# A change to a kernel

A Trainium2 kernel in Tile for eight cores. Each change is traced through the code before it is run; then its result is given, and at the end why.

## The inputs

From the reference program:

~~~python
D_MODEL = 1024
BATCH = 1
SEQ = 512
DEPTH = 2
POOL_WIDTH = D_MODEL // 4
FOURIER_WIDTH = D_MODEL // 4
ATTN_WIDTH = D_MODEL // 2
POOL_WINDOWS = (2, 4, 8, 16)
N_POOL_GROUPS = len(POOL_WINDOWS)
POOL_GROUP_DIM = POOL_WIDTH // N_POOL_GROUPS
N_FOURIER_GROUPS = 4
FOURIER_GROUP_DIM = FOURIER_WIDTH // N_FOURIER_GROUPS
ATTN_HEADS = 4
ATTN_HEAD_DIM = ATTN_WIDTH // (2 * ATTN_HEADS)
ATTN_V_DIM = 2 * ATTN_HEAD_DIM
Q_BLOCK = 128
D_FF = 2816
IN_COLS = POOL_WIDTH + FOURIER_WIDTH + 3 * ATTN_WIDTH
NORM_EPS = 1e-6
kernel_name = "hybrid_pool_fourier_diffattn_macaron_encoder"
_drawn_inputs = setup_float32
def setup_float32(seed: int = 0) -> dict:
    key = jax.random.key(0)
    ks = jax.random.split(key, 24)
    f32 = jnp.float32
    def nrm(k, shape, fan_in):
        return jax.random.normal(k, shape, f32) * (fan_in ** -0.5)
    def gain(k, shape):
        return 1.0 + 0.05 * jax.random.normal(k, shape, f32)
    return {
        "x": jax.random.normal(ks[0], (BATCH, SEQ, D_MODEL), f32),
        "ffn1_norm": gain(ks[1], (DEPTH, D_MODEL)),
        "ffn1_w_gate": nrm(ks[2], (DEPTH, D_MODEL, D_FF), D_MODEL),
        "ffn1_w_up": nrm(ks[3], (DEPTH, D_MODEL, D_FF), D_MODEL),
        "ffn1_w_down": nrm(ks[4], (DEPTH, D_FF, D_MODEL), D_FF),
        "mix_norm": gain(ks[5], (DEPTH, D_MODEL)),
        "w_in": nrm(ks[6], (DEPTH, D_MODEL, IN_COLS), D_MODEL),
        "pool_w": nrm(ks[7], (DEPTH, N_POOL_GROUPS, POOL_GROUP_DIM, POOL_GROUP_DIM), POOL_GROUP_DIM),
        "pool_scale": gain(ks[8], (DEPTH, POOL_WIDTH)),
        "fourier_w": nrm(ks[9], (DEPTH, FOURIER_WIDTH, FOURIER_WIDTH), FOURIER_WIDTH),
        "lam_q1": 0.1 * jax.random.normal(ks[10], (DEPTH, ATTN_HEAD_DIM), f32),
        "lam_k1": 0.1 * jax.random.normal(ks[11], (DEPTH, ATTN_HEAD_DIM), f32),
        "lam_q2": 0.1 * jax.random.normal(ks[12], (DEPTH, ATTN_HEAD_DIM), f32),
        "lam_k2": 0.1 * jax.random.normal(ks[13], (DEPTH, ATTN_HEAD_DIM), f32),
        "attn_head_norm": gain(ks[14], (DEPTH, ATTN_WIDTH)),
        "w_out": nrm(ks[15], (DEPTH, D_MODEL, D_MODEL), D_MODEL),
        "ffn2_norm": gain(ks[16], (DEPTH, D_MODEL)),
        "ffn2_w_gate": nrm(ks[17], (DEPTH, D_MODEL, D_FF), D_MODEL),
        "ffn2_w_up": nrm(ks[18], (DEPTH, D_MODEL, D_FF), D_MODEL),
        "ffn2_w_down": nrm(ks[19], (DEPTH, D_FF, D_MODEL), D_FF),
        "final_norm": gain(ks[20], (D_MODEL,)),
    }
def setup_float32(seed=0):
    import zlib
    import numpy as np
    out = dict(_drawn_inputs(seed))
    spreads = {}
    factors = {'lam_k1': 2.683}
    for name, (base, spread) in spreads.items():
        noise = np.random.default_rng([zlib.crc32(name.encode()), seed]).standard_normal(out[name].shape)
        drawn = base * np.exp(spread * noise) if base else spread * noise
        out[name] = __import__('jax').numpy.asarray(drawn.astype(out[name].dtype))
    for name, factor in factors.items():
        out[name] = (out[name] * factor).astype(out[name].dtype)
    return out
def setup_inputs():
    return {k: jnp.asarray(v).astype(jnp.bfloat16) for k, v in setup_float32(0).items()}
~~~

## The kernel

This version passes the check below. Parts that the changes do not touch are left out, as marked.

~~~python
import math
import ml_dtypes
import numpy as np
import concourse.bass as bass
from concourse import mybir
F32 = mybir.dt.float32
BF = mybir.dt.bfloat16
I32 = mybir.dt.int32
AF = mybir.ActivationFunctionType
OP = mybir.AluOpType
ET = mybir.EngineType
GROUPS = [list(range(8))]
EPS = 1e-6
# ... lines 14 to 27 left out
def _tables():
# ... lines 29 to 53 left out
    win = -np.abs(p[:, None] - y[None, :]).astype(np.float32)
# ... lines 55 to 65 left out
def kernel(tc, ins, outs):
    nc = tc.nc
    PE, ACT, DVE, SP = nc.tensor, nc.scalar, nc.vector, nc.sync
# ... lines 69 to 77 left out
    with contextlib.ExitStack() as st:
        cpool = st.enter_context(tc.sbuf_pool(name="const", bufs=1))
        wpool = st.enter_context(tc.sbuf_pool(name="work", bufs=2))
        psum = st.enter_context(tc.psum_pool(name="psum", bufs=1))
        st.enter_context(tc.manual_schedule(engines={ET.PE, ET.Activation, ET.DVE, ET.Pool, ET.SP}))
        def big(shape, dt=F32):
            return psum.tile(shape, dt, name="big", tag="big", bufs=4)
        def aux(shape, dt=F32):
            return psum.tile(shape, dt, name="aux", tag="aux", bufs=1)
        def ssum(shape, dt=F32):
            return psum.tile(shape, dt, name="ss", tag="ss", bufs=1)
        def gated(dma, on):
            if on is not None:
                tc.add_manual_dep(
                    dma.ins, on.ins.name,
# ... lines 93 to 95 left out
        x2 = ins["x"][0] if len(ins["x"].shape) == 3 else ins["x"]
        xo = cpool.tile([32, 2, 1024], BF, name="xo")
        ident = cpool.tile([128, 384], BF, name="ident")
        rows0 = cpool.tile([8, 128], BF, name="rows0")
        rows = cpool.tile([60, 128], BF, name="rows")
        dum = cpool.tile([1, 2], F32, name="dum")
        DVE.memset(dum[:], 0.0)
        def warm_table(func):
            ACT.activation(dum[:, 1:2], dum[:, 0:1], func)
        ACT.dma_start(out=ident[:], in_=t_id[:, :])
        SP.dma_start(out=xo[:, 0, :], in_=x2[bass.ds(rank * 32, 32), :])
        ACT.dma_start(out=rows0[:], in_=ins["ffn1_norm"][0].rearrange("(k p) -> k p", p=128))
        SP.dma_start(out=xo[:, 1, :], in_=x2[bass.ds(rank * 32 + 256, 32), :])
        nc.gpsimd.memset(rows[:], 0.0)
        warm_table(AF.Silu)
        I1 = ident[:, 0:128]
        I05 = ident[:, 128:256]
        ONES = ident[:, 256:384]
        def load_rows():
            for l in range(2):
                for i, nm in enumerate(("ffn1_norm", "mix_norm", "ffn2_norm")):
                    SP.dma_start(out=rows[l * 24 + i * 8 : l * 24 + i * 8 + 8, :], in_=ins[nm][l].rearrange("(k p) -> k p", p=128))
            SP.dma_start(out=rows[48:56, :], in_=ins["final_norm"][:].rearrange("(k p) -> k p", p=128))
            SP.dma_start(out=rows[56:58, :], in_=ins["attn_head_norm"][:, bass.ds(head * 128, 128)])
            SP.dma_start(out=rows[58:60, 0:64], in_=ins["pool_scale"][:, bass.ds(head * 64, 64)])
        wg, wu, wd = {}, {}, {}
        def ffn_loads(l, f):
            wg[l, f] = cpool.tile([128, 8, 352], BF, name=f"wg{l}{f}", tag=f"wg{f}")
            wu[l, f] = cpool.tile([128, 8, 352], BF, name=f"wu{l}{f}", tag=f"wu{f}")
            wd[l, f] = cpool.tile([128, 3, 1024], BF, name=f"wd{l}{f}", tag=f"wd{f}")
            g = ins[f"ffn{f}_w_gate"][l].rearrange("(k p) c -> p k c", p=128)
            u = ins[f"ffn{f}_w_up"][l].rearrange("(k p) c -> p k c", p=128)
            d = ins[f"ffn{f}_w_down"][l]
            out = []
            for k in (0, 4):
                out.append(lambda on, k=k: gated(SP.dma_start(out=wg[l, f][:, k : k + 4, :], in_=g[:, k : k + 4, :]), on))
                out.append(lambda on, k=k: gated(SP.dma_start(out=wu[l, f][:, k : k + 4, :], in_=u[:, k : k + 4, :]), on))
            out.append(lambda on: gated(SP.dma_start(out=wd[l, f][:, 0:2, :], in_=d[0:256, :].rearrange("(k p) c -> p k c", p=128)), on))
# ... lines 134 to 140 stand in the diff
            win[l] = cpool.tile([128, 8, 448], BF, name=f"win{l}", tag="win")
            woa[l] = cpool.tile([128, 1024], BF, name=f"woa{l}", tag="woa")
            wop[l] = cpool.tile([64, 1024], BF, name=f"wop{l}", tag="wop")
            wof[l] = cpool.tile([128, 2, 1024], BF, name=f"wof{l}", tag="wof")
            fw[l] = cpool.tile([64, 256], BF, name=f"fw{l}", tag="fw")
            pw[l] = cpool.tile([32, 64], BF, name=f"pw{l}", tag="pw")
        def mix_loads(l):
            mix_alloc(l)
            W = ins["w_in"][l].rearrange("(k p) c -> p k c", p=128)
            WO = ins["w_out"][l]
            out = []
            for o, base, n, mul in ((128, 1024, 128, head), (0, 512, 128, head), (256, 1536, 128, head)):
                out.append(lambda on, o=o, base=base, n=n, mul=mul: gated(
                    SP.dma_start(out=win[l][:, :, o : o + n], in_=W[:, :, bass.ds(mul * n + base, n)]), on))
            def small(on):
                gated(SP.dma_start(out=win[l][:, :, 384:416], in_=W[:, :, bass.ds(rank * 32, 32)]), on)
                gated(SP.dma_start(out=win[l][:, :, 416:448], in_=W[:, :, bass.ds(rank * 32 + 256, 32)]), on)
            out.append(small)
            def wo(on):
                gated(SP.dma_start(out=fw[l][:], in_=ins["fourier_w"][l][bass.ds(head * 64, 64), :]), on)
                gated(SP.dma_start(out=pw[l][:], in_=ins["pool_w"][l].rearrange("g c d -> (g c) d")[bass.ds(rank * 32, 32), :]), on)
                gated(SP.dma_start(out=wof[l][:], in_=WO[256:512, :].rearrange("(k p) c -> p k c", p=128)), on)
            out.append(wo)
            def wo2(on):
                gated(SP.dma_start(out=wop[l][:], in_=WO[bass.ds(head * 64, 64), :]), on)
                gated(SP.dma_start(out=woa[l][:], in_=WO[bass.ds(head * 128 + 512, 128), :]), on)
            out.append(wo2)
            return out
        dft = cpool.tile([128, 2, 4, 512], BF, name="dft")
        pmat = cpool.tile([128, 4, 512], BF, name="pmat")
        csm = cpool.tile([64, 64], BF, name="csm")
        bias = cpool.tile([128, 2, 512], F32, name="bias")
        sel = cpool.tile([128, 256], BF, name="sel")
        def ld_small(on):
            gated(SP.dma_start(out=csm[:], in_=t_csm[bass.ds(qh * 64, 64), :]), on)
            gated(SP.dma_start(out=sel[:], in_=t_sel[bass.ds(qh * 128, 128), :]), on)
        def ld_bias(on):
            for h in range(2):
                gated(SP.dma_start(out=bias[:, h, :], in_=t_bias[bass.ds(head * 128, 128), bass.ds((384 - 256 * h) - qh * 128, 512)]), on)
        def ld_dft(on, i):
            gated(SP.dma_start(out=dft[:, i], in_=t_dft[:, i * 2048 : (i + 1) * 2048].rearrange("p (k t) -> p k t", k=4)), on)
        def ld_pool(on):
            gated(SP.dma_start(out=pmat[:], in_=t_pool[bass.ds(head * 128, 128), :].rearrange("p (k t) -> p k t", k=4)), on)
        res = [psum.tile([128, 8, 32], F32, name=f"res{h}", bufs=1) for h in range(2)]
        for h in range(2):
            for d in range(8):
                PE.matmul(res[h][:, d, :], xo[:, h, d * 128 : (d + 1) * 128], I1[0:32, 0:32],
                          start=(d == 0), stop=(d == 7), skip_group_check=True)
        gcol = cpool.tile([128, 60], F32, name="gcol")
        gcol0 = cpool.tile([128, 8], F32, name="gcol0")
        tp0 = ssum([128, 8], BF)
        PE.transpose(tp0[:], rows0[:], I1[0:8, 0:8])
        DVE.tensor_copy(gcol0[:], tp0[:])
        def gains():
            tp = aux([128, 60], BF)
            PE.transpose(tp[:], rows[:], I1[0:60, 0:60])
            DVE.tensor_copy(gcol[:], tp[:])
        hT = [cpool.tile([128, 8, 8, 32], BF, name=f"hT{h}") for h in range(2)]
        recv = [cpool.tile([128, 8, 256], BF, name=f"recv{h}") for h in range(2)]
        send = [cpool.tile([128, 8, 8, 32], BF, name=f"send{h}") for h in range(2)]
        class Coll:
            def __init__(self, outap, h):
                self.cm = tc.collective(replica_groups=GROUPS, shared_outs=[outap], sems=1, stream=h)
                self.outap = outap
                self.cc = self.cm.__enter__()
            def fire(self, in_ap, **kw):
                inc = self.cc.remote_dma_broadcast_einops(self.outap, in_ap, remote_sem=self.cc.sems[0], **kw)
                self.cc.wait_inc(self.cc.sems[0], inc, acquire=[self.outap])
                self.cm.__exit__(None, None, None)
        def flat(t):
            return t.rearrange("p a b c -> p a (b c)")
        state = {"coll": None}
        def open_a2a(h):
            state["coll"] = Coll(recv[h][:], h)
        def fire_a2a(h):
            state["coll"].fire(flat(send[h][:]), rearrange="R p S f -> S p R f")
        def open_ag(h):
            state["coll"] = Coll(flat(hT[h][:]), h)
        def reduce_in(h, scale_ap):
            def go():
                for r in range(8):
# ... lines 222 to 232 stand in the diff
            else:
                DVE.tensor_tensor(out=b, in0=y, in1=y, op=OP.mult)
                DVE.tensor_tensor(out=a, in0=b, in1=v, op=OP.mult)
# ... lines 236 to 247 stand in the diff
                ss = ssum([128, 32])
                for d in range(8):
                    PE.matmul(ss[:], ONES, box["sq"][:, d, :], start=(d == 0), stop=(d == 7))
# ... lines 251 to 259 stand in the diff
            ev["n"] += 1
# ... lines 261 to 281 stand in the diff
                box = {}
                def part(which, k0):
                    def go():
                        if "pg" not in box:
# ... lines 286 to 297 stand in the diff
                def go():
                    if j not in pos:
                        pos[j] = (aux if j == 0 else big)([128, 2, 256])
                    po = pos[j]
                    for i in range(2):
                        d = 2 * j + i
                        for ft in fts:
                            K = 128 if ft < 2 else 96
                            MM(po[:, i, :], wd[l, f][:K, ft, d * 128 : (d + 1) * 128], act[:K, ft, :],
                               start=(ft == 0 and i == 0), stop=(ft == 2 and i == 1), skip_group_check=True)
                    if 2 not in fts:
# ... lines 309 to 319 stand in the diff
            units += [down(0, (0, 1)), down(1, (0, 1)), down(0, (2,)), down(1, (2,)), down(2, (0, 1, 2)), down(3, (0, 1, 2))]
            return units
        def run(units, inserts):
            for i, u in enumerate(units):
                for fn in inserts.get(i, ()):
                    fn()
                u()
            for i in sorted(inserts):
                if i >= len(units):
                    for fn in inserts[i]:
                        fn()
        def paced(loads, positions, inserts):
            for fn, p in zip(loads, positions):
                inserts.setdefault(p, []).append(lambda fn=fn: fn(last["mm"]))
        def chain_inserts(h, sc, gc, at=(6, 7, 8)):
            p1, p2, _ = norm_pieces(h, gc)
            return {at[0]: [reduce_in(h, sc), p1], at[1]: [], at[2]: [p2]}
        lamt = cpool.tile([2, 258], F32, name="lamt")
        lv = cpool.tile([2, 4, 64], BF, name="lv")
        nlam = [cpool.tile([128, 1], F32, name=f"nlam{l}") for l in range(2)]
        w2 = [cpool.tile([96, 1024], BF, name=f"w2{l}") for l in range(2)]
        hns = cpool.tile([128, 2], F32, name="hns")
        def lam_setup():
            ACT.dma_start(out=lamt[:], in_=t_lam[:, :])
            for i, nm in enumerate(("lam_q1", "lam_k1", "lam_q2", "lam_k2")):
                ACT.dma_start(out=lv[:, i, :], in_=ins[nm][:, :])
        lsum = cpool.tile([2, 4], F32, name="lsum")
        def lam_exp():
            for i in range(2):
                lp = wpool.tile([2, 64], F32, name="lp")
                DVE.tensor_tensor(out=lp[:], in0=lv[:, 2 * i, :], in1=lv[:, 2 * i + 1, :], op=OP.mult)
                DVE.tensor_reduce(out=lsum[:, i : i + 1], in_=lp[:], axis=mybir.AxisListType.X, op=OP.add)
            ACT.activation(lsum[:, 2:4], lsum[:, 0:2], AF.Exp)
            DVE.tensor_tensor(out=lsum[:, 0:1], in0=lsum[:, 2:3], in1=lsum[:, 3:4], op=OP.subtract)
            DVE.tensor_tensor(out=lsum[:, 1:2], in0=lsum[:, 0:1], in1=lamt[:, 256:257], op=OP.add)
            for l in range(2):
                lam_init = 0.8 - 0.6 * math.exp(-0.3 * l)
                DVE.tensor_scalar(out=hns[:, l : l + 1], in0=gcol[:, 56 + l : 57 + l], scalar1=0.375 * (1.0 - lam_init), scalar2=None, op0=OP.mult)
        def lam_spread():
            for l in range(2):
                pl = big([128, 1])
                PE.matmul(pl[:], lamt[:, l * 128 : (l + 1) * 128], lsum[:, 1:2], start=True, stop=True)
                DVE.tensor_copy(nlam[l][:], pl[:])
        pts = cpool.tile([64, 32], BF, name="pts")
        mts = cpool.tile([128, 2, 64], BF, name="mts")
        def prep_a(l):
            pt = big([64, 32], BF)
            PE.transpose(pt[:], pw[l][:], I1[0:32, 0:32])
            mt = big([128, 2, 64])
            for k in range(2):
                PE.matmul(mt[:, k, :], fw[l][:, k * 128 : (k + 1) * 128], csm[:], start=True, stop=True)
            DVE.tensor_scalar(out=pts[:], in0=pt[:], scalar1=gcol[0:64, 58 + l : 59 + l], scalar2=None, op0=OP.mult)
            DVE.tensor_copy(mts[:], mt[:])
        def prep_b(l):
            for n in range(2):
                pg = big([96, 512])
                for k in range(2):
                    PE.matmul(pg[0:64, :], mts[:, k, :], wof[l][:, k, n * 512 : (n + 1) * 512], start=(k == 0), stop=(k == 1))
                PE.matmul(pg[64:96, :], pts[:], wop[l][:, n * 512 : (n + 1) * 512], start=True, stop=True)
                ACT.activation(w2[l][:, n * 512 : (n + 1) * 512], pg[:], AF.Copy)
        kT = cpool.tile([128, 512], BF, name="kT")
        qT = cpool.tile([128, 2, 128], BF, name="qT")
        vu = cpool.tile([128, 4, 192], BF, name="vu")
        zT = cpool.tile([96, 512], BF, name="zT")
        oT = [cpool.tile([128, 256], BF, name=f"oT{h}") for h in range(2)]
        ppid = PE.partition_id()
        def mixer(l):
            warm_table(AF.Exp)
            hcs, S, pr, st_ = {}, {}, {}, {}
            zb = {}
            def win_k(h):
                pk = big([128, 256])
                for k in range(8):
                    MM(pk[:], win[l][:, k, 128:256], hT[h][:, :, k, :], start=(k == 0), stop=(k == 7))
                ACT.activation(kT[:, h * 256 : (h + 1) * 256], pk[:], AF.Copy)
            def win_c(h):
                hc = wpool.tile([128, 8, 256], BF, name="hc")
                DVE.tensor_copy(hc[:].rearrange("p k (r i) -> p k r i", r=8), hT[h][:].rearrange("p r k i -> p k r i"))
                hcs[h] = hc
            def win_q(h):
                pq = big([128, 128])
# ... lines 401 to 412 stand in the diff
                z = zb["z"]
                for a, lo, m in ((0, 160, dft[:, 0]), (32, 160, dft[:, 1]), (64, 128, pmat)):
                    for t in range(t0, t1):
                        MM(z[a : a + 32, :], vu[:, t, lo : lo + 32], m[:, t, :], start=(t == 0), stop=(t == 3), skip_group_check=True)
                if t1 == 4:
                    ACT.activation(zT[:], z[:], AF.Copy)
            def score(h):
                for j in range(2):
                    s = big([128, 512])
                    MM(s[:], qT[64 * j : 64 * j + 64, h, :], kT[64 * j : 64 * j + 64, :], start=True, stop=True)
                    S[h, j] = s
            def smax(h, j):
                if j == 0:
                    st_[h] = wpool.tile([128, 8], F32, name="stt")
                stt = st_[h]
                sb = wpool.tile([128, 512], F32, name=f"sb{j}")
                DVE.tensor_tensor_reduce(out=sb[:], in0=S[h, j][:], in1=bias[:, h, :], scale=-1.0, scalar=3.0e38,
                                         op0=OP.add, op1=OP.min, accum_out=stt[:, j : j + 1])
# ... lines 431 to 449 stand in the diff
                    pr["o"] = ssum([128, 2, 128])
                o = pr["o"][:, h, :]
                for t in range(4):
                    MM(o, pr[h, "T"][:, t, :], vu[:, t, 0:128], start=(t == 0), stop=(t == 3), skip_group_check=True)
            def onorm(h):
# ... lines 455 to 465 stand in the diff
                MM(ot[:], pr[h, "n"][:], sel[:], start=True, stop=True)
                ACT.activation(oT[h][:], ot[:], AF.Copy)
            po = {}
            def wout_lin(h, js):
                for j in js:
                    po[h, j] = big([128, 2, 256])
                    for i in range(2):
                        d = 2 * j + i
                        MM(po[h, j][:, i, :], w2[l][:, d * 128 : (d + 1) * 128], zT[:, h * 256 : (h + 1) * 256],
                           start=(i == 0), stop=False, skip_group_check=True)
            def wout_att(h, js):
                for j in js:
                    for i in range(2):
                        d = 2 * j + i
                        MM(po[h, j][:, i, :], woa[l][:, d * 128 : (d + 1) * 128], oT[h][:], start=False, stop=(i == 1), skip_group_check=True)
                    evac(send[h][:, :, 2 * j : 2 * j + 2, :].rearrange("p s d i -> p d s i"), po[h, j][:].rearrange("p d (s i) -> p d s i", s=8))
            win_c(0)
            win_k(0)
            prep_a(l)
            win_q(0)
# ... lines 486 to 523 stand in the diff
            wout_att(0, range(4))
            fire_a2a(0)
            open_a2a(1)
            onorm(1)
            wout_lin(1, range(4))
            osel(1)
# ... lines 530 to 561 stand in the diff
            open_ag(1)
            mixer(l)
# ... lines 564 to 603 stand in the diff
~~~

## The check

Each version is built for the chip and then run in the instruction-level simulator with its race detector on. The run must end, and the outputs must be finite and agree with the reference within bounds. A version can fail by a data race, a semaphore race, a deadlock, NaN or inf, wrong values, a read of memory that it has not written, or a refusal by the build. The simulator fills memory that was never written with NaN and refuses most reads of bytes that still belong to an earlier tile. Tile gives a tile its slot at its first write; tiles of one tag take their slots in the order in which the code first writes them, while other ready work may be reordered; a deadlock over slots is found when the kernel is built. The race detector takes semaphore waits and drains, with what follows from them, as order. Queue order serves between TensorE's matmuls and transposes, except in the row-tile case below; on another engine it does not order a compute instruction's write after an earlier compute instruction's read, whatever the distance. It also counts as data races, when nothing orders them, two engines on one PSUM bank and 32-partition quadrant, reads included; two matmuls from different row tiles of one tiling mode into one bank and quadrant; and two Pool instructions in which different Q7 cores both read or both write the same 16 partitions, the cores being counted from each operand's start partition. A wait on an engine's compute instruction covers its earlier compute instructions. Most reads of SBUF or PSUM bytes last written under another tensor's name are refused, padding included.

## Change 1, to the kernel above

~~~diff
--- before.py
+++ after.py
@@ -134,7 +134,7 @@
             out.append(lambda on: gated(SP.dma_start(out=wd[l, f][0:96, 2, :], in_=d[256:352, :]), on))
             return out
         first = ffn_loads(0, 1)
-        for fn in first[:4]:
+        for fn in first[:2]:
             fn(None)
         win, woa, wop, wof, fw, pw = {}, {}, {}, {}, {}, {}
         def mix_alloc(l):
@@ -222,11 +222,11 @@
                     PE.matmul(res[h][:].rearrange("p a b -> p (a b)"), scale_ap, recv[h][:, r, :],
                               start=False, stop=(r == 7), skip_group_check=True)
             return go
-        def rsqrt(src, scale, shape):
+        def rsqrt(src, scale, shape, eps=EPS, parts=128):
             n = shape[1]
             t = wpool.tile([128, 5, n], F32, name=f"rq{n}")
-            v, y, a, b, r = t[:, 0], t[:, 1], t[:, 2], t[:, 3], t[:, 4]
-            DVE.tensor_scalar(out=v, in0=src, scalar1=scale, scalar2=EPS, op0=OP.mult, op1=OP.add)
+            v, y, a, b, r = (t[:parts, i] for i in range(5))
+            DVE.tensor_scalar(out=v, in0=src, scalar1=scale, scalar2=eps, op0=OP.mult, op1=OP.add)
             DVE.tensor_scalar(out=y.bitcast(I32), in0=v.bitcast(I32), scalar1=-0.5, scalar2=float(0x5F3759DF), op0=OP.mult, op1=OP.add)
             if n == 1:
                 DVE.tensor_scalar(out=a, in0=y, scalar1=y, scalar2=v, op0=OP.mult, op1=OP.mult)
@@ -236,12 +236,13 @@
             DVE.scalar_tensor_tensor(out=b, in0=a, scalar=-10.0 / 3.0, in1=a, op0=OP.add, op1=OP.mult)
             DVE.scalar_tensor_tensor(out=r, in0=b, scalar=5.0, in1=y, op0=OP.add, op1=OP.mult)
             return r
-        def norm_pieces(h, gc, final=False, gt=None):
+        rb = cpool.tile([128, 256], F32, name="rb")
+        def norm_pieces(h, gc, gt=None):
             box = {}
             def p1():
+                xg = wpool.tile([128, 8, 32], F32, name="xg")
                 sq = wpool.tile([128, 8, 32], BF, name="sq")
                 ACT.activation(sq[:], res[h][:], AF.Square)
-                xg = wpool.tile([128, 8, 32], F32, name="xg")
                 DVE.tensor_tensor(out=xg[:], in0=res[h][:], in1=(gt or gcol)[:, gc : gc + 8].unsqueeze(2).to_broadcast([128, 8, 32]), op=OP.mult)
                 box.update(sq=sq, xg=xg)
             def p2():
@@ -251,9 +252,24 @@
                 rs = rsqrt(ss[:], 1.0 / 1024, [128, 32])
                 hh = wpool.tile([128, 8, 32], BF, name="hh")
                 DVE.scalar_tensor_tensor(out=hh[:], in0=box["xg"][:], scalar=0.375, in1=rs.unsqueeze(1).to_broadcast([128, 8, 32]), op0=OP.mult, op1=OP.mult)
-                box["hh"] = hh
-                if not final:
-                    state["coll"].fire(box["hh"][:].rearrange("p a b -> p (a b)"), repeat="R p f -> S p R f")
+                state["coll"].fire(hh[:].rearrange("p a b -> p (a b)"), repeat="R p f -> S p R f")
+            return p1, p2, box
+        def late_norm(h, gc, gt=None):
+            box = {}
+            def p1():
+                xg = wpool.tile([128, 8, 32], BF, name="xgb")
+                sq = wpool.tile([128, 8, 32], BF, name="sq")
+                box["xg"] = DVE.tensor_tensor(out=xg[:], in0=res[h][:], in1=(gt or gcol)[:, gc : gc + 8].unsqueeze(2).to_broadcast([128, 8, 32]), op=OP.mult)
+                state["coll"].fire(xg[:].rearrange("p a b -> p (a b)"), repeat="R p f -> S p R f")
+                ACT.activation(sq[:], res[h][:], AF.Square)
+                state["coll"] = Coll(rb[:].rearrange("p (r i) -> p r i", r=8), 2)
+                box["sq"] = sq
+            def p2():
+                ss = ssum([128, 32])
+                for d in range(8):
+                    PE.matmul(ss[:], ONES, box["sq"][:, d, :], start=(d == 0), stop=(d == 7))
+                rs = rsqrt(ss[:], 1.0 / 1024, [128, 32])
+                state["coll"].fire(rs, repeat="R p f -> S p R f")
             return p1, p2, box
         ev = {"n": 0}
         def evac(out, in_):
@@ -261,21 +277,28 @@
             if ev["n"] % 2:
                 return DVE.tensor_copy(out, in_)
             return ACT.activation(out, in_, AF.Copy)
-        for h in range(2):
-            open_ag(h)
-            p1, p2, _ = norm_pieces(h, 0, gt=gcol0)
-            p1()
-            p2()
+        open_ag(0)
+        p1, p2, box = late_norm(0, 0, gt=gcol0)
+        p1()
+        p2()
+        for fn in first[2:4]:
+            fn(box["xg"])
+        open_ag(1)
+        p1, p2, _ = norm_pieces(1, 0, gt=gcol0)
+        p1()
+        p2()
         for fn in first[4:]:
-            fn(None)
+            fn(box["xg"])
         load_rows()
         last = {"mm": None}
         def MM(*a, **k):
             last["mm"] = PE.matmul(*a, **k)
             return last["mm"]
-        def ffn_units(l, f, h):
+        ffn_act = {}
+        def ffn_units(l, f, h, late=False):
             units = []
             act = wpool.tile([128, 3, 256], BF, name="act")
+            ffn_act[0] = act
             rhs = hT[h]
             def gate(ft):
                 M = 128 if ft < 2 else 96
@@ -286,12 +309,22 @@
                             box["pg"] = big([128, 2, 256])
                         w = (wg if which == 0 else wu)[l, f]
                         for k in range(k0, k0 + 4):
-                            MM(box["pg"][:M, which, :], w[:, k, ft * 128 : ft * 128 + M], rhs[:, :, k, :], start=(k == 0), stop=(k == 7))
+                            MM(box["pg"][:M, which, :], w[:, k, ft * 128 : ft * 128 + M], rhs[:, :, k, :],
+                               start=(k == 0 and (which == 0 or not late)), stop=(k == 7), skip_group_check=True)
                         if which == 1 and k0 == 4:
                             sil = wpool.tile([128, 256], BF, name="sil")
-                            ACT.activation(sil[:M], box["pg"][:M, 0, :], AF.Silu)
-                            DVE.tensor_tensor(out=act[:M, ft, :], in0=sil[:M], in1=box["pg"][:M, 1, :], op=OP.mult)
+                            if late:
+                                gu = wpool.tile([128, 2, 256], F32, name="gu")
+                                for i in range(2):
+                                    DVE.scalar_tensor_tensor(out=gu[:M, i], in0=box["pg"][:M, i, :], scalar=0.375, in1=rb[:M], op0=OP.mult, op1=OP.mult)
+                                g_, u_ = gu[:M, 0], gu[:M, 1]
+                            else:
+                                g_, u_ = box["pg"][:M, 0, :], box["pg"][:M, 1, :]
+                            ACT.activation(sil[:M], g_, AF.Silu)
+                            DVE.tensor_tensor(out=act[:M, ft, :], in0=sil[:M], in1=u_, op=OP.mult)
                     return go
+                if late and ft == 0:
+                    return [part(0, 0), part(1, 0), part(0, 4), part(1, 4)]
                 return [part(0, 0), part(0, 4), part(1, 0), part(1, 4)]
             pos = {}
             def down(j, fts):
@@ -309,11 +342,7 @@
                         return
                     dst = send[h][:, :, 2 * j : 2 * j + 2, :].rearrange("p s d i -> p d s i")
                     src = po[:].rearrange("p d (s i) -> p d s i", s=8)
-                    if j < 3:
-                        evac(dst, src)
-                    else:
-                        DVE.tensor_copy(dst[:, 0], src[:, 0])
-                        ACT.activation(dst[:, 1], src[:, 1], AF.Copy)
+                    evac(dst, src)
                 return go
             for ft in range(3):
                 units += gate(ft)
@@ -401,12 +430,14 @@
                 for k in range(8):
                     MM(pq[:], win[l][:, k, 0:128], hT[h][:, bass.ds((ppid % 2) * 4, 4), k, :], start=(k == 0), stop=(k == 7))
                 ACT.activation(qT[:, h, :], pq[:], AF.Copy, scale=0.125)
-            def win_v(t):
-                h, o = t // 2, (t % 2) * 128
-                pv = big([128, 192])
-                for k in range(8):
-                    MM(pv[:], hcs[h][:, k, o : o + 128], win[l][:, k, 256:448], start=(k == 0), stop=(k == 7))
-                ACT.activation(vu[:, t, :], pv[:], AF.Copy)
+            def win_v(h):
+                pv = ssum([128, 2, 192])
+                for t in range(2):
+                    for k in range(8):
+                        MM(pv[:, t, :], hcs[h][:, k, t * 128 : t * 128 + 128], win[l][:, k, 256:448], start=(k == 0), stop=(k == 7), skip_group_check=True)
+                zb["v", h] = pv
+            def evac_v(h):
+                DVE.tensor_copy(vu[:, 2 * h : 2 * h + 2, :], zb["v", h][:])
             def four(t0, t1):
                 if "z" not in zb:
                     zb["z"] = aux([96, 512])
@@ -431,19 +462,23 @@
                 p = wpool.tile([128, 512], BF, name=f"p{j}")
                 ACT.activation(p[:], sb[:], AF.Exp, bias=stt[:, j : j + 1], scale=-1.0, accum_out=stt[:, 2 + j : 3 + j])
                 pr[h, j] = p
-            def comb(h):
+            def coef(h):
                 stt = st_[h]
-                DVE.reciprocal(stt[:, 4:6], stt[:, 2:4])
-                DVE.tensor_scalar(out=stt[:, 6:7], in0=stt[:, 2:3], scalar1=stt[:, 5:6], scalar2=nlam[l][:], op0=OP.mult, op1=OP.mult)
-                pc = wpool.tile([128, 512], BF, name="pc")
-                DVE.scalar_tensor_tensor(out=pc[:], in0=pr[h, 1][:], scalar=stt[:, 6:7], in1=pr[h, 0][:], op0=OP.mult, op1=OP.add)
-                pr[h, "c"] = pc
-            def ptr(h):
-                tpp = big([128, 4, 128], BF)
+                cd = wpool.tile([128, 128], BF, name="cd")
+                DVE.reciprocal(stt[:, 4:5], stt[:, 3:4])
+                DVE.tensor_scalar(out=stt[:, 6:7], in0=stt[:, 2:3], scalar1=stt[:, 4:5], scalar2=nlam[l][:], op0=OP.mult, op1=OP.mult)
+                DVE.tensor_scalar(out=cd[:], in0=I1, scalar1=stt[:, 6:7], scalar2=None, op0=OP.mult)
+                DVE.tensor_scalar(out=stt[:, 7:8], in0=stt[:, 2:3], scalar1=stt[:, 2:3], scalar2=EPS, op0=OP.mult, op1=OP.mult)
+                pr[h, "d"] = cd
+            def ptr(h, j):
+                if j == 0:
+                    pr[h, "t"] = big([128, 4, 128])
                 for t in range(4):
-                    PE.transpose(tpp[:, t, :], pr[h, "c"][:, t * 128 : (t + 1) * 128], I1)
+                    MM(pr[h, "t"][:, t, :], pr[h, j][:, t * 128 : (t + 1) * 128], I1 if j == 0 else pr[h, "d"][:],
+                       start=(j == 0 and t == 0), stop=(j == 1 and t == 3), skip_group_check=True)
+            def pcopy(h):
                 pT = wpool.tile([128, 4, 128], BF, name="pT")
-                DVE.tensor_copy(pT[:], tpp[:])
+                ACT.activation(pT[:], pr[h, "t"][:], AF.Copy)
                 pr[h, "T"] = pT
             def pv(h):
                 if h == 0:
@@ -455,11 +490,11 @@
                 stt = st_[h]
                 o = pr["o"][:, h, :]
                 osq = wpool.tile([128, 128], F32, name="osq")
-                ss = wpool.tile([128, 2], F32, name="oss")
-                ACT.activation(osq[:], o, AF.Square, scale=stt[:, 4:5], accum_out=ss[:, 0:1])
-                rr = rsqrt(ss[:, 0:1], 1.0 / 128, [128, 1])
+                ss = wpool.tile([128, 1], F32, name="oss")
+                DVE.tensor_tensor_reduce(out=osq[:], in0=o, in1=o, scale=1.0, scalar=0.0, op0=OP.mult, op1=OP.add, accum_out=ss[:])
+                rr = rsqrt(ss[:], 1.0 / 128, [128, 1], eps=stt[:, 7:8])
                 on = wpool.tile([128, 128], BF, name="on")
-                DVE.tensor_scalar(out=on[:], in0=o, scalar1=stt[:, 4:5], scalar2=rr, op0=OP.mult, op1=OP.mult)
+                DVE.tensor_scalar(out=on[:], in0=o, scalar1=rr, scalar2=None, op0=OP.mult)
                 pr[h, "n"] = on
             def osel(h):
                 ot = aux([128, 256])
@@ -486,38 +521,43 @@
             if l == 0:
                 lam_exp()
             win_v(0)
+            evac_v(0)
             p1, p2, _ = norm_pieces(1, l * 24 + 8)
             reduce_in(1, I05)()
             p1()
-            win_v(1)
+            prep_b(l)
             p2()
-            prep_b(l)
             DVE.tensor_scalar(out=woa[l][:], in0=woa[l][:], scalar1=hns[:, l : l + 1], scalar2=None, op0=OP.mult)
             if l == 0:
                 lam_spread()
             four(0, 2)
             open_a2a(0)
+            win_c(1)
             win_k(1)
-            win_c(1)
             nxt = ffn_loads(l, 2)
             for fn in nxt:
                 fn(last["mm"])
+            win_q(1)
             score(0)
             smax(0, 0)
             smax(0, 1)
-            win_q(1)
-            win_v(2)
             score(1)
             smax(1, 0)
-            win_v(3)
-            comb(0)
             smax(1, 1)
-            four(2, 4)
-            ptr(0)
+            win_v(1)
+            coef(0)
+            evac_v(1)
+            coef(1)
+            ptr(0, 0)
+            ptr(0, 1)
+            pcopy(0)
+            ptr(1, 0)
+            four(2, 3)
             pv(0)
+            ptr(1, 1)
+            pcopy(1)
             onorm(0)
-            comb(1)
-            ptr(1)
+            four(3, 4)
             pv(1)
             wout_lin(0, range(4))
             osel(0)
@@ -530,32 +570,34 @@
             wout_att(1, range(4))
             fire_a2a(1)
             open_ag(0)
+            p1, p2, _ = late_norm(0, l * 24 + 16)
+            reduce_in(0, I1)()
+            p1()
+            p2()
+            open_ag(1)
+            p1, p2, _ = norm_pieces(1, l * 24 + 16)
+            reduce_in(1, I1)()
+            p1()
             warm_table(AF.Silu)
-            for h in range(2):
-                p1, p2, _ = norm_pieces(h, l * 24 + 16)
-                reduce_in(h, I1)()
-                p1()
-                p2()
-                if h == 0:
-                    open_ag(1)
+            p2()
         lam_setup()
         GC = {(0, 1): 0, (0, 2): 16, (1, 1): 24, (1, 2): 40}
         for l in range(2):
             ins_ = {}
             if l == 0:
                 ml = mix_loads(0)
-                ins_[2] = [gains]
-                paced(ml + [ld_small, lambda on: ld_dft(on, 0), lambda on: ld_dft(on, 1)], (0, 2, 4, 5, 7, 8, 9, 10, 12), ins_)
+                ins_[10] = [gains]
+                paced(ml + [ld_small, lambda on: ld_dft(on, 0)], (0, 1, 2, 3, 4, 6, 7, 8), ins_)
             else:
                 ins_ = chain_inserts(1, I05, l * 24)
-                paced(mix_loads(1), (1, 2, 3, 3, 4, 4), ins_)
+                paced(ml[3:], (0, 0, 1), ins_)
             ins_.setdefault(11, []).append(lambda: open_a2a(0))
-            run(ffn_units(l, 1, 0), ins_)
+            run(ffn_units(l, 1, 0, late=(l == 0)), ins_)
             fire_a2a(0)
             open_ag(0)
             ins_ = chain_inserts(0, I05, l * 24 + 8)
             if l == 0:
-                paced([ld_pool, ld_bias], (3, 4), ins_)
+                paced([lambda on: ld_dft(on, 1), ld_pool, ld_bias], (0, 1, 2), ins_)
             ins_.setdefault(11, []).append(lambda: open_a2a(1))
             run(ffn_units(l, 1, 1), ins_)
             fire_a2a(1)
@@ -564,40 +606,78 @@
             ins_ = {}
             ins_.setdefault(11, []).append(lambda: open_a2a(0))
             if l == 0:
-                paced(ffn_loads(1, 1), (1, 2, 3, 4, 5, 6), ins_)
-            run(ffn_units(l, 2, 0), ins_)
+                paced(ffn_loads(1, 1), (0, 1, 2, 3, 4, 5), ins_)
+            run(ffn_units(l, 2, 0, late=True), ins_)
             fire_a2a(0)
             if l == 0:
                 open_ag(0)
                 ins_ = chain_inserts(0, I05, 24)
+                ml = mix_loads(1)
+                paced(ml[:3], (0, 0, 1), ins_)
                 ins_.setdefault(11, []).append(lambda: open_a2a(1))
                 run(ffn_units(l, 2, 1), ins_)
                 fire_a2a(1)
                 open_ag(1)
-        outg = [cpool.tile([32, 8, 1024], BF, name=f"outg{h}") for h in range(2)]
         o2 = outs[0][0] if len(outs[0].shape) == 3 else outs[0]
-        def fin_norm(h):
-            return norm_pieces(h, 48, final=True)
-        def fin_out(h, box):
-            tf = big([32, 8, 128], BF)
+        outg = cpool.tile([32, 8, 1024], BF, name="outg")
+        outq = [cpool.tile([16, 8, 1024], BF, name=f"outq{q}") for q in range(2)]
+        sendq = [cpool.tile([128, 8, 8, 16], BF, name=f"sendq{q}") for q in range(2)]
+        recvq = [cpool.tile([128, 8, 128], BF, name=f"recvq{q}") for q in range(2)]
+        def fin_a(h, t0, n):
+            sq = wpool.tile([128, 8, n], BF, name=f"fsq{n}")
+            xg = wpool.tile([128, 8, n], BF, name=f"fxg{n}")
+            r_ = res[h][:, :, t0 : t0 + n]
+            DVE.tensor_tensor(out=xg[:], in0=r_, in1=gcol[:, 48:56].unsqueeze(2).to_broadcast([128, 8, n]), op=OP.mult)
+            ACT.activation(sq[:], r_, AF.Square)
+            return sq, xg
+        def fin_b(sq, xg, n):
+            tf = [big([n, 4, 128], BF) for _ in range(2)]
             for d in range(8):
-                PE.transpose(tf[:, d, :], box["hh"][:, d, :], I1)
-            ho = wpool.tile([32, 1024], BF, name="ho")
-            tff = tf[:].rearrange("p a b -> p (a b)")
-            DVE.tensor_copy(ho[:, 0:512], tff[:, 0:512])
-            ACT.activation(ho[:, 512:1024], tff[:, 512:1024], AF.Copy)
+                PE.transpose(tf[d // 4][:, d % 4, :], xg[:, d, :], I1)
+            ss = ssum([n, 1])
+            for d in range(8):
+                PE.matmul(ss[:], sq[:, d, :], ONES[:, 0:1], start=(d == 0), stop=(d == 7))
+            rs = rsqrt(ss[:], 1.0 / 1024, [n, 1], parts=n)
+            rs2 = wpool.tile([32, 1], F32, name="rs2")
+            DVE.tensor_scalar(out=rs2[:n], in0=rs, scalar1=0.375, scalar2=None, op0=OP.mult)
+            ho = wpool.tile([n, 1024], BF, name=f"ho{n}")
+            ACT.activation(ho[:, 512:1024], tf[1][:].rearrange("p a b -> p (a b)"), AF.Copy, scale=rs2[:n])
+            DVE.tensor_scalar(out=ho[:, 0:512], in0=tf[0][:].rearrange("p a b -> p (a b)"), scalar1=rs2[:n], scalar2=None, op0=OP.mult)
+            return ho
+        def fin_0():
+            sq, xg = fbox["a"]
+            ho = fin_b(sq, xg, 32)
             state["coll"].fire(ho[:], repeat="R p f -> S p R f")
-            SP.dma_start(out=o2[h * 256 : (h + 1) * 256, :].rearrange("(r i) d -> i r d", r=8), in_=outg[h][:])
-        def open_out(h):
-            state["coll"] = Coll(outg[h][:], h)
-        open_out(0)
-        p1, p2, box0 = fin_norm(0)
-        ins_ = {6: [reduce_in(0, I05), p1], 8: [p2], 10: [lambda: fin_out(0, box0)], 11: [lambda: open_a2a(1)]}
-        run(ffn_units(1, 2, 1), ins_)
-        fire_a2a(1)
-        open_out(1)
-        p1, p2, box1 = fin_norm(1)
-        reduce_in(1, I05)()
-        p1()
-        p2()
-        fin_out(1, box1)
+            SP.dma_start(out=o2[0:256, :].rearrange("(r i) d -> i r d", r=8), in_=outg[:])
+        fbox = {}
+        def fin_0a():
+            reduce_in(0, I05)()
+            fbox["a"] = fin_a(0, 0, 32)
+        state["coll"] = Coll(outg[:], 0)
+        units = ffn_units(1, 2, 1)[:12]
+        run(units, {6: [fin_0a], 8: [fin_0]})
+        act = ffn_act[0]
+        for q in range(2):
+            state["coll"] = Coll(recvq[q][:], q)
+            for jj in range(2):
+                po = big([128, 4, 128])
+                for i in range(4):
+                    d = 4 * jj + i
+                    for ft in range(3):
+                        K = 128 if ft < 2 else 96
+                        MM(po[:, i, :], wd[1, 2][:K, ft, d * 128 : (d + 1) * 128],
+                           act[:K, ft, :].rearrange("p (s i) -> p s i", s=8)[:, :, q * 16 : q * 16 + 16],
+                           start=(ft == 0), stop=(ft == 2), skip_group_check=True)
+                evac(sendq[q][:, :, 4 * jj : 4 * jj + 4, :].rearrange("p s d i -> p d s i"), po[:].rearrange("p d (s i) -> p d s i", s=8))
+            state["coll"].fire(sendq[q][:].rearrange("p a b c -> p a (b c)"), rearrange="R p S f -> S p R f")
+        fb = []
+        for q in range(2):
+            for r in range(8):
+                PE.matmul(res[1][:, :, q * 16 : q * 16 + 16], I05, recvq[q][:, r, :],
+                          start=False, stop=(r == 7), skip_group_check=True)
+            fb.append(fin_a(1, q * 16, 16))
+            state["coll"] = Coll(outq[q][:], q)
+            ho = fin_b(*fb[q], 16)
+            state["coll"].fire(ho[:], repeat="R p f -> S p R f")
+            dst = o2[256:512, :].rearrange("(r i) d -> i r d", r=8)[q * 16 : q * 16 + 16]
+            SP.dma_start(out=dst, in_=outq[q][:])
~~~

### Trace

1. Hunks in order.
- First loads: `first[:2]` ungated, the rest gated on `box["xg"]`.
- `rsqrt` gains `eps` and `parts`.
- New `rb` [128,256] F32. `norm_pieces` loses `final`. New `late_norm` (tag `xgb`, a `Coll` on stream 2).
- `ffn_units` gains `late`, tag `gu`, and one `start` per bank.
- `down` always uses `evac`.
- Mixer: `win_v(h)` moves to tag `ss`; `comb` becomes `coef` plus an accumulating `ptr`; `onorm` squares on DVE; the order changes.
- Driver: load positions move.
- Tail: `outg` (one), `outq`, `sendq`, `recvq` (two each), `fin_a`, `fin_b`.

2. First loads. `p1,p2,box = late_norm(0,...)` runs p1 before `fn(box["xg"])`, so the DVE instruction exists. The later `p1, p2, _` leaves `box` alone. This closes.

3. `rsqrt`. The generator yields five `t[:parts, i]`. With n=1 and parts=16 or 32, every operand keeps that partition count and starts at partition 0. `eps=stt[:, 7:8]` is a [128,1] pointer scalar beside an immediate, which is legal.

4. `late_norm`. The order is `open_ag`, p1 fires `xgb`, `state["coll"]` becomes the `rb` collective, p2 fires `rs` [128,32]. Does `rb` column order match? `rb` is (r i), and `rhs[:, :, k, :]` also runs r then i, 256 columns. `gu = pg*0.375*rb` carries the factor that `hh` carried. Late is set for (l=0,f=1,h=0) and for f=2,h=0 in both layers, exactly where `late_norm(0,...)` ran. At l=1,f=1 `chain_inserts` uses `norm_pieces`, and late is false there.

5. Late accumulation in one bank. `pg` is [128,2,256] F32, 2048 B. For ft=0 the order is gate k 0-3, up k 0-3, gate 4-7, up 4-7. Only gate k=0 has start: it clears the bank's bits in the written quadrants. Up k=0 finds its columns clear and overwrites; both then add. For ft=2, M=96 covers three quadrants for both halves. The Trainium skill's PSUM page gives this idiom, so it closes.

6. `win_v(h)` on `ss`. [128,2,192] F32 is 1536 B, one bank. t=1's start clears bits only after t=0 is complete, and data stays. Slot order is win_v(0), evac_v(0), p2's `ss`, win_v(1), evac_v(1), `pr["o"]`. Each earlier tile has its last read written before the next first write. No cycle appears.

7. `big` (4 slots) in the mixer. Four S tiles are live after score(1); smax reads free them; `pr[0,"t"]` and `pr[1,"t"]` take two, which `pcopy` frees; `wout_lin(0)` takes four. Order holds. `z` on `aux` ends at four(3,4), ahead of osel(0).

8. `ptr`. j=0,t=0 starts and clears the bank; t=1..3 overwrite clear bits; j=1 adds `p1.T @ diag(c)`. Result is p0.T + c·p1.T, as `comb` formed. `coef`: c = s0·(1/s1)·nlam, and stt7 = s0²·EPS. `o·rsqrt(mean o² + EPS·s0²)` equals the old normalised form. The arithmetic closes.

9. `onorm` operands: `DVE.tensor_tensor_reduce(out=osq[:], in0=o, in1=o, ...)` with `o = pr["o"][:, h, :]`, and `pr["o"] = ssum([128, 2, 128])`. Both tensor inputs are PSUM. Previously `ACT.activation(osq[:], o, AF.Square, ...)` took one. Is this legal? The Trainium skill's PSUM page says a VectorE instruction may take at most one tensor input from PSUM, and that a second one is read as zeros without an error. Neither input is a pointer scalar, so no exception applies. If it is not refused and zeros are modelled, the sum is 0, rr is about 2667/s0, and the attention branch is far out. `smax` by contrast pairs PSUM with SBUF `bias`. This is a fault in operand rules.

10. Tail arithmetic. `po` [128,4,128] is one bank; each i finishes before the next start. `act` viewed as (s i) and cut to 16 gives 128 columns; `sendq` [128,8,8,16] matches. `recvq[q][:, r, :]` is 128 columns into `res[1][:, :, q*16:+16]`, 8×16, accumulating on set bits. `outq[q]` [16,8,1024] matches the DRAM slice. `units[:12]` ends with all gates, so `act` is complete.

11. Space. `outg` was 2×16384 B and is now 16384 + 2×16384; a 16-partition tile still reserves its bytes on all partitions. Const pool: small leading tiles and `xo` 5384; wg/wu 22528; wd 12288; win 7168; wo/fw/pw 8832; tables 17024; gcol 272; hT/recv/send 24576; rb 1024; lam, w2, pts, mts 5992; kT..oT 5120; outg/outq/sendq/recvq 57344. Sum 167552 B.

12. Work pool, one set: rq 660, xg 1024, sq/hh/xgb 1536, act 1536, sil 512, gu 2048, lp 256, hc 4096, stt 32, sb 4096, p 2048, cd 256, pT 1024, osq/oss/on 772, fsq/fxg 1536, rs2 4, ho 4096. Sum 25532, times 2 is 51064. Total is 218616 B. 224 KiB less 16 KiB scratch is 212992 B, so the total is roughly 5624 B over. The earlier version, counted alike, comes to 182256 B and fits. The SBUF page of the Trainium skill gives that roughly 208 KiB as usable. Whether this build reserves the scratch is not printed, but it is the stated figure.

13. Driver loads. `ml + 2` gives 8 functions for 8 positions; `ml[:3]` and `ml[3:]` split the six of `mix_loads(1)`, written after mixer(0). `gains` at unit 10 takes `aux` before down(0) at 12. These close.

14. Weighing. Two findings point at the build: the pools sum past usable SBUF, and a DVE instruction reads both tensors from PSUM. Both are certain on any schedule. If neither were refused, the zero-read would give wrong values. The forecast is a refusal at build.

Verdict before the run: the build refuses it (chance of passing: 21 in 100).

### Result

The version was refused by the build.

~~~text
AssertionError: custom_op TENSOR_TENSOR_REDUCE: in0 and in1 are both PSUM; copy one to SBUF first
~~~

## Trying a fix

Step 9 found this: in `onorm`, the new `tensor_tensor_reduce` takes `o`, a slice of the PSUM tile `pr["o"]`, as both in0 and in1, which TENSOR_TENSOR_REDUCE refuses. A repair can put one factor in SBUF; a copy inside `onorm` keeps the squaring on DVE.

~~~diff
--- before.py
+++ after.py
@@ -492,5 +492,7 @@
                 osq = wpool.tile([128, 128], F32, name="osq")
                 ss = wpool.tile([128, 1], F32, name="oss")
-                DVE.tensor_tensor_reduce(out=osq[:], in0=o, in1=o, scale=1.0, scalar=0.0, op0=OP.mult, op1=OP.add, accum_out=ss[:])
+                oc = wpool.tile([128, 128], F32, name="oc", tag="osq")
+                DVE.tensor_copy(oc[:], o)
+                DVE.tensor_tensor_reduce(out=osq[:], in0=o, in1=oc[:], scale=1.0, scalar=0.0, op0=OP.mult, op1=OP.add, accum_out=ss[:])
                 rr = rsqrt(ss[:], 1.0 / 128, [128, 1], eps=stt[:, 7:8])
                 on = wpool.tile([128, 128], BF, name="on")
~~~

`o` stays in PSUM and `oc` is F32 in SBUF, the pairing `smax` already uses. `oc` and `osq` take the two slots of tag `osq`, in program order, so space is unchanged and no slot cycle forms. The refusal came while the mixer was being traced, so the tail and the allocation are untested. Step 12's total of 218616 B against about 208 KiB is the main risk; if the scratch is reserved, a space refusal follows. Chance of passing: 42 in 100.

The patched version was refused by the build.

~~~text
ValueError: Not enough space for pool "work" with 50 kb per partition, max_allocated=0 in MemoryType.SB. There was 44.0625 kb per partition left
Pool allocated at kernel.py:80
~~~

### A second try, on top of the first

The first fault is gone: TENSOR_TENSOR_REDUCE is no longer refused, and the space fault that it hid shows now. The first patch added no space. The message gives 50 kb wanted by pool "work" and 44.0625 kb left, 6080 B too few. Step 12's set of 25532 B, with the small tiles `rq1`, `oss` and `rs2` padded to 32 B each, is 25600 B, and two sets are 51200 B, which is 50 kb. The change's tail in `fin_b` adds `ho32` and `ho16` of 2048 B each, 8192 B over two slots. A repair has to free at least 6080 B. The tag `hc` has two slots of 4096 B, last read by `win_v(1)` of the last mixer, before the tail starts. Giving `ho` that tag frees 8192 B and keeps every buffer of the change and its double buffering.

~~~diff
--- before.py
+++ after.py
@@ -643,5 +643,5 @@
             rs2 = wpool.tile([32, 1], F32, name="rs2")
             DVE.tensor_scalar(out=rs2[:n], in0=rs, scalar1=0.375, scalar2=None, op0=OP.mult)
-            ho = wpool.tile([n, 1024], BF, name=f"ho{n}")
+            ho = wpool.tile([n, 1024], BF, name=f"ho{n}", tag="hc")
             ACT.activation(ho[:, 512:1024], tf[1][:].rearrange("p a b -> p (a b)"), AF.Copy, scale=rs2[:n])
             DVE.tensor_scalar(out=ho[:, 0:512], in0=tf[0][:].rearrange("p a b -> p (a b)"), scalar1=rs2[:n], scalar2=None, op0=OP.mult)
~~~

Pool "work" falls from 51200 B to 43008 B, 42 kb against 44.0625 kb. Each `ho` is written in full before its broadcast reads it. The third takes the slot of the first, so it waits for the half-0 send, which needs nothing later; `hh` is rotated in the same way. What remains is whatever the two refusals hid: a race or an order fault among the collectives of the tail, or wrong values, since no run has reached the simulator. Chance of passing: 66 in 100.

The patched version passed the check.

The second run passed: the square stays on DVE with one factor from SBUF, and the pools fit. The patches cure both refusals; the patched version was not run on a chip. They give up separate slots for `ho`: the third waits for the first's send. "adds `ho32` and `ho16`" is false for the first: the kernel already had `ho`, 2048 B per slot, so only `ho16` is new.

## Why change 1 failed

The deciding rule is the one that step 9 takes from the Trainium skill's PSUM page: a VectorE instruction may take at most one tensor input from PSUM. Before the change `onorm` was protected by squaring with `ACT.activation(osq[:], o, AF.Square, scale=stt[:, 4:5], accum_out=ss[:, 0:1])`, which has a single tensor input.

The second fault is one of space. The rule is step 12's, from the skill's SBUF page: 16 KiB of the 224 KiB per partition is descriptor scratch, and all pools share the rest. Besides that, Tile pads each tile's bytes per partition to a multiple of 32 B, which step 12 does not count. The kernel before the change fitted because its tail had no `outq`, `sendq`, `recvq` or `ho16`, and its feed-forward part no `gu`. By step 11 the tail's constant buffers alone come to 57344 B, against 32768 B for the two `outg` tiles before.

On a chip. The build refuses this version, so no program exists and nothing reaches a chip.

The trace in hindsight. The forecast was right. Step 9 decided it; its question of whether the build refuses the operands is settled by the first message.

Steps 11, 12 and 14 found the second fault too, and the first try's run bears them out: the room left shows that the scratch is reserved, which step 12 had left open. Step 12's count omits padding: the "work" pool takes 51200 B, not 51064 B. By the message the excess is 6080 B, against step 12's roughly 5624 B; padding accounts for only part of that difference. Padded, the const pool takes 167712 B, 160 B above step 11's sum. Padding the printed tiles (`dum`, `gcol`, `lamt`, `nlam0`, `nlam1`, `hns`, `lsum`) to 32 B accounts for those 160 B.

Step 12 also errs slightly in "The earlier version, counted alike, comes to 182256 B". The removed `ss = wpool.tile([128, 2], F32, name="oss")` takes 8 B where the new one takes 4, so with two buffers that sum is 182264 B. Step 1's "one `start` per bank" holds only where `late` is true: otherwise the gate and the up product each keep their own start. In the patched version `ho` shares tag `hc`, which brings "work" to 43008 B.

To carry over. When a square or product over a matmul result moves from ScalarE to a two-input VectorE op, check which memory each tensor input lives in: passing the same PSUM slice twice counts as two PSUM inputs. A refusal can hide a second one, so settle the space total, with padding, as well.
